# A change to a kernel

A Trainium2 kernel in Tile. Each change is traced through the code before it is run; then its result is given, and at the end why.

## The inputs

From the reference program:

~~~python
D_MODEL = 1024
BATCH = 1
SEQ = 512
DEPTH = 1
GRID_W = 64
CTX_LEN = 256
EPS = 1e-6
N_MOD = 6
SGU_WIDTH = 1024
SGU_CHUNK = 128
SGU_GROUPS = 8
SGU_GROUP_DIM = SGU_WIDTH // SGU_GROUPS
GLA_HEADS = 4
GLA_KEY_DIM = D_MODEL // 2
GLA_VAL_DIM = D_MODEL
GLA_HEAD_K = GLA_KEY_DIM // GLA_HEADS
GLA_HEAD_V = GLA_VAL_DIM // GLA_HEADS
GLA_RANK = 16
GLA_GATE_NORMALIZER = 16.0
GLA_CHUNK = 64
D_FF = 2816
CONV_K = 3
IN_SPLITS = (SGU_WIDTH, SGU_WIDTH, GLA_KEY_DIM, GLA_VAL_DIM, D_MODEL, D_MODEL, GLA_KEY_DIM, GLA_VAL_DIM, 2 * GLA_RANK)
D_IN = sum(IN_SPLITS)
OFF_KVG = sum(IN_SPLITS[:6])
kernel_name = "hybrid_sgu_gla_convglu_prefix_dit"
_drawn_inputs = setup_inputs
def setup_inputs(seed: int = 0) -> dict:
    key = jax.random.key(seed)
    ks = jax.random.split(key, 32)
    def nrm(k, shape, scale):
        return jax.random.normal(k, shape, jnp.float32) * scale
    def gain(k, shape):
        return 1.0 + nrm(k, shape, 0.1)
    D = D_MODEL
    return {
        "x": nrm(ks[0], (BATCH, SEQ, D), 1.0),
        "c": nrm(ks[1], (BATCH, D), 1.0),
        "ctx": nrm(ks[2], (BATCH, CTX_LEN, D), 1.0),
        "c_ctx": nrm(ks[3], (D,), 1.0),
        "w_ada": nrm(ks[4], (DEPTH, D, N_MOD * D), 0.5 * D ** -0.5),
        "b_ada": nrm(ks[5], (DEPTH, N_MOD * D), 0.01),
        "norm1_g": gain(ks[6], (DEPTH, D)),
        "norm2_g": gain(ks[7], (DEPTH, D)),
        "w_in": nrm(ks[8], (DEPTH, D, D_IN), D ** -0.5),
        "sgu_ln_g": gain(ks[9], (DEPTH, SGU_WIDTH)),
        "sgu_ln_b": nrm(ks[10], (DEPTH, SGU_WIDTH), 0.01),
        "sgu_w": nrm(ks[11], (DEPTH, SGU_GROUPS, SGU_CHUNK, SGU_CHUNK), 0.5 * SGU_CHUNK ** -0.5),
        "sgu_b": gain(ks[12], (DEPTH, SGU_GROUPS, SGU_CHUNK)),
        "gla_w2": nrm(ks[13], (DEPTH, 2, GLA_RANK, GLA_KEY_DIM), GLA_RANK ** -0.5),
        "gla_b2": nrm(ks[14], (DEPTH, 2, GLA_KEY_DIM), 0.1),
        "gla_norm_g": gain(ks[15], (DEPTH, GLA_VAL_DIM)),
        "w_br_a": nrm(ks[16], (DEPTH, SGU_WIDTH, D), SGU_WIDTH ** -0.5),
        "w_br_b": nrm(ks[17], (DEPTH, GLA_VAL_DIM, D), GLA_VAL_DIM ** -0.5),
        "w_o": nrm(ks[18], (DEPTH, D, D), D ** -0.5),
        "ffn_w_up": nrm(ks[19], (DEPTH, D, 2 * D_FF), D ** -0.5),
        "ffn_conv_w": nrm(ks[20], (DEPTH, CONV_K, CONV_K, D_FF), 1.0 / CONV_K),
        "ffn_conv_b": nrm(ks[21], (DEPTH, D_FF), 0.01),
        "ffn_w_down": nrm(ks[22], (DEPTH, D_FF, D), D_FF ** -0.5),
        "final_norm_g": gain(ks[23], (D,)),
    }
def setup_inputs(seed=0):
    import zlib
    import numpy as np
    out = dict(_drawn_inputs(seed))
    spreads = {}
    factors = {'ctx': 4.032,
     'c_ctx': 6.136,
     'b_ada': 5.034,
     'sgu_ln_g': 8.0,
     'sgu_ln_b': 64.0,
     'sgu_b': 4.652,
     'gla_w2': 2.708,
     'gla_b2': 8.0,
     'gla_norm_g': 5.028,
     'ffn_conv_b': 31.983}
    for name, (base, spread) in spreads.items():
        noise = np.random.default_rng([zlib.crc32(name.encode()), seed]).standard_normal(out[name].shape)
        drawn = base * np.exp(spread * noise) if base else spread * noise
        out[name] = __import__('jax').numpy.asarray(drawn.astype(out[name].dtype))
    for name, factor in factors.items():
        out[name] = (out[name] * factor).astype(out[name].dtype)
    return out
~~~

## The kernel

This version passes the check below. Parts that the changes do not touch are left out, as marked.

~~~python
from contextlib import ExitStack
import concourse.bass as bass
import concourse.tile as tile
from concourse import mybir
from concourse.masks import make_identity
from concourse._compat import with_exitstack
F32 = mybir.dt.float32
F32R = mybir.dt.float32r
BF16 = mybir.dt.bfloat16
U32 = mybir.dt.uint32
AF = mybir.ActivationFunctionType
ALU = mybir.AluOpType
AX = mybir.AxisListType
P = 128
D = 1024
S = 512
LC = 256
KT = 8
NH = 4
FF = 2816
FT = 22
GW = 64
EPS = 1e-6
O_U, O_VS, O_Q, O_R, O_GA, O_GB, O_K, O_V, O_LR = 0, 1024, 2048, 2560, 3584, 4608, 5632, 6144, 7168
HEAP = 44
LATE = 27
AHEAD = 3
@with_exitstack
def backbone_kernel(
    stack: ExitStack,
    tc: tile.TileContext,
    x, c, ctx, c_ctx, w_ada, b_ada, norm1_g, norm2_g, w_in, sgu_ln_g, sgu_ln_b, sgu_w, sgu_b,
    gla_w2, gla_b2, gla_norm_g, w_br_a, w_br_b, w_o, ffn_w_up, ffn_conv_w, ffn_conv_b,
    ffn_w_down, final_norm_g, out,
):
    nc = tc.nc
    V, A, G, T = nc.vector, nc.scalar, nc.gpsimd, nc.tensor
    cp = stack.enter_context(tc.tile_pool(name="cp", bufs=1))
    wp = stack.enter_context(tc.tile_pool(name="wp", bufs=5))
    hp = stack.enter_context(tc.tile_pool(name="hp", bufs=HEAP))
    lp = stack.enter_context(tc.tile_pool(name="lp", bufs=LATE))
    sp = stack.enter_context(tc.tile_pool(name="sp", bufs=8))
    pm = stack.enter_context(tc.tile_pool(name="pm", bufs=4, space=bass.MemoryType.PSUM))
    pg = stack.enter_context(tc.tile_pool(name="pg", bufs=4, space=bass.MemoryType.PSUM))
    cnt = [0]
    def nm(s):
        cnt[0] += 1
        return f"{s}_{cnt[0]}"
    def heap(shape, dt=F32, s="h"):
        return hp.tile(shape, dt, tag="h", name=nm(s))
    def late(shape, dt=F32, s="l"):
        return lp.tile(shape, dt, tag="l", name=nm(s))
    def small(n, s="s"):
        return sp.tile([P, n], F32, tag=f"sm{n}", name=nm(s))
    def mm():
        return pm.tile([P, 512], F32, tag="mm", name=nm("mm"))
    def gl():
        return pg.tile([P, 512], F32, tag="gl", name=nm("gl"))
    def const(shape, s, dt=F32):
        return cp.tile(shape, dt, tag=s, name=s)
    dma = nc.sync.dma_start
    ident = const([P, P], "ident")
    make_identity(nc, ident)
    ones = const([P, P], "ones")
    G.memset(ones, 1.0)
    maskf = const([P, P], "maskf")
    G.affine_select(out=maskf, in_=ones, pattern=[[1, P]], base=0, channel_multiplier=-1,
                    compare_op=ALU.is_ge, fill=0.0)
    maskb = const([P, P], "maskb")
    G.affine_select(out=maskb, in_=ones, pattern=[[-1, P]], base=0, channel_multiplier=1,
                    compare_op=ALU.is_ge, fill=0.0)
    eps_t = const([P, 1], "eps_t")
    G.memset(eps_t, EPS)
    one_t = const([P, 1], "one_t")
    G.memset(one_t, 1.0)
    masks = (maskf.bitcast(U32), maskb.bitcast(U32))
    r8 = lambda ap: ap.rearrange("(a p) -> a p", p=P)
    adma = nc.scalar.dma_start
    A.preload_act_table_set("natural_log_exp_and_others")
    rows_a = late([72, P], s="rows")
    for o, ap in ((0, c[0]), (8, c_ctx), (16, norm1_g[0]), (24, b_ada[0])):
        adma(rows_a[o:o + ap.shape[0] // P, :], r8(ap))
    def tok_load(ap, n, pool):
        tiles = []
        for t in range(n):
            pair = [pool([P, 512], s="xin") for _ in range(2)]
            for hf in range(2):
                dma(pair[hf], ap[t * P:(t + 1) * P, hf * 512:(hf + 1) * 512])
            tiles.append(pair)
        return tiles
    xin = tok_load(x[0], 4, heap)
    specs = []
    def w_cols(w, c0, n=P, k0=0, kn=KT):
        specs.append((w[k0 * P:(k0 + kn) * P, c0:c0 + n].rearrange("(k p) c -> p k c", p=P), kn, n))
    wi = w_in[0]
    FIRST = [(O_LR, 32), (O_K, P), (O_Q, P), (O_K + P, P), (O_Q + P, P)]
    for h in range(NH):
        if h >= 2:
            w_cols(wi, O_K + h * P)
            w_cols(wi, O_Q + h * P)
        w_cols(wi, O_V + h * 256, 256, 0, 4)
        w_cols(wi, O_V + h * 256, 256, 4, 4)
    for q in range(4):
        w_cols(wi, O_VS + q * 256, 256, 0, 4)
        w_cols(wi, O_VS + q * 256, 256, 4, 4)
    for j in range(KT):
        w_cols(wi, O_U + j * P)
    for j in range(KT):
        w_cols(wi, O_GA + j * P)
        w_cols(w_br_a[0], j * P)
    for j in range(KT):
        w_cols(wi, O_R + j * P)
    for j in range(KT):
        w_cols(wi, O_GB + j * P)
        w_cols(w_br_b[0], j * P)
    for q in range(4):
        w_cols(w_o[0], q * 256, 256, 0, 4)
        w_cols(w_o[0], q * 256, 256, 4, 4)
    for f in range(FT):
        w_cols(ffn_w_up[0], f * P)
        w_cols(ffn_w_up[0], FF + f * P)
    for half in range(2):
        for k in range(FT // 2):
            w_cols(ffn_w_down[0], half * 512, 512, 2 * k, 2)
    raws, splits = {}, {}
    pos = [0, 0, 0]
    def stream_load(upto):
        while pos[0] < min(upto, len(specs)):
            i = pos[0]
            ap, kn, n = specs[i]
            raw = wp.tile([P, kn, n], F32, tag="raw", name=nm("raw"), bufs=4)
            dma(raw, ap)
            raws[i] = raw
            pos[0] += 1
    def stream_split(upto):
        while pos[1] < min(upto, len(specs)):
            i = pos[1]
            stream_load(i + 1)
            _, kn, n = specs[i]
            raw = raws.pop(i)
            wh = wp.tile([P, kn, n], F32R, tag="wh", name=nm("wh"))
            wl = wp.tile([P, kn, n], F32R, tag="wl", name=nm("wl"))
            A.copy(wh, raw)
            V.tensor_tensor(wl, raw, wh.bitcast(F32), op=ALU.subtract)
            splits[i] = (wh, wl)
            pos[1] += 1
    def weights():
        i = pos[2]
        pos[2] += 1
        stream_split(i + 2)
        stream_load(i + 1 + AHEAD)
        return splits.pop(i)
    NG = 4
    KG = KT // NG
    CG = KG * P
    fw = []
    for i, (c0, n) in enumerate(FIRST):
        wn = 96 if n == 32 else n
        raw = const([P, KT, n], "raw0") if i == 0 else wp.tile([P, KT, n], F32, tag="raw", name=nm("raw"), bufs=4)
        fw.append((raw, wp.tile([P, KT, wn], F32R, tag="wh", name=nm("wh")),
                   wp.tile([P, KT, wn], F32R, tag="wl", name=nm("wl"))))
    def ada_load(g):
        wa = []
        for kp in range(4):
            for kind in range(2):
                t_ = late([P, 2, CG], s="wa")
                c0 = kind * D + g * CG
                dma(t_, w_ada[0, kp * 256:(kp + 1) * 256, c0:c0 + CG].rearrange("(k p) c -> p k c", p=P))
                wa.append(t_)
        return wa
    def first_load(g):
        for (raw, _, _), (c0, n) in zip(fw, FIRST):
            dma(raw[:, g * KG:(g + 1) * KG, :],
                wi[g * CG:(g + 1) * CG, c0:c0 + n].rearrange("(k p) c -> p k c", p=P))
    was = {0: ada_load(0)}
    first_load(0)
    was[1] = ada_load(1)
    first_load(1)
    rows_b = late([40, P], s="rows")
    for o, ap in ((0, norm2_g[0]), (8, sgu_ln_g[0]), (16, sgu_ln_b[0]), (24, gla_norm_g[0])):
        G.dma_start(rows_b[o:o + 8, :], r8(ap))
    G.dma_start(rows_b[32:40, :], gla_b2[0].rearrange("d (h p) -> (d h) p", p=P))
    w2r = []
    for d in range(2):
        raw = late([96, 512], s="w2r")
        G.memset(raw, 0.0)
        for m in range(3):
            G.dma_start(raw[32 * m + 16 * d:32 * m + 16 * d + 16, :], gla_w2[0, d])
        w2r.append(raw)
    bg = []
    def tick(n=1):
        for _ in range(n):
            while bg:
                try:
                    next(bg[0])
                    break
                except StopIteration:
                    bg.pop(0)
    def drain():
        while bg:
            tick()
    def split_act(src, n=512, s="a", lo_pool=heap):
        hi = heap([P, n], F32R, s=s + "h")
        lo = lo_pool([P, n], F32R, s=s + "l")
        V.tensor_copy(hi, src)
        V.tensor_tensor(lo, src, hi.bitcast(F32), op=ALU.subtract)
        return hi, lo
    def prod_cm(ps, w, acts, c0=0, n=512):
        wh, wl = w
        for k in range(KT):
            ah, al = acts[k]
            for i, (a, b) in enumerate(((wh, ah), (wh, al), (wl, ah))):
                T.matmul(ps, a[:, k, :], b[:, c0:c0 + n], start=(k == 0 and i == 0),
                         stop=(k == KT - 1 and i == 2))
    def prod_tm(ps, w2, acts, t):
        for k in range(KT):
            wh, wl = w2[k // 4]
            ah, al = acts[k]
            for i, (a, b) in enumerate(((ah, wh), (ah, wl), (al, wh))):
                T.matmul(ps, a[:, t * P:(t + 1) * P], b[:, k % 4, :], start=(k == 0 and i == 0),
                         stop=(k == KT - 1 and i == 2))
    def rstd_of(ss, n, dim):
        r = small(n, "rstd")
        A.activation(r, ss, AF.Sqrt, bias=eps_t, scale=1.0 / dim)
        V.reciprocal(r, r)
        return r
    def columns(rows, n, name):
        ps = mm()
        T.transpose(ps[:, :n], rows, ident[:n, :n])
        cols_ = const([P, n], name)
        V.tensor_copy(cols_, ps[:, :n])
        return cols_
    vec_a = columns(rows_a, 72, "vec_a")
    cT, n1g, bada = vec_a[:, 0:16], vec_a[:, 16:24], vec_a[:, 24:72]
    warm = mm()
    for i in range(10):
        T.matmul(warm[:, :256], ones, ident.unsqueeze(1).to_broadcast([P, 2, P]), start=True, stop=True)
    wsb = small(1, "warm")
    V.tensor_copy(wsb, warm[:, 0:1])
    sg = small(16, "sg")
    A.activation(sg, cT, AF.Exp, scale=-1.0)
    V.tensor_scalar(sg, sg, 1.0, None, op0=ALU.add)
    V.reciprocal(sg, sg)
    cs = const([P, KT, 32], "cs")
    V.memset(cs, 0.0)
    V.tensor_tensor(cs[:, :, 0], cT[:, 0:8], sg[:, 0:8], op=ALU.mult)
    V.tensor_tensor(cs[:, :, 1], cT[:, 8:16], sg[:, 8:16], op=ALU.mult)
    def rstd_ln(ss, n, dim):
        v, r, t_ = small(n, "v"), small(n, "r"), small(n, "t")
        V.tensor_scalar(v, ss, 1.0 / dim, EPS, op0=ALU.mult, op1=ALU.add)
        A.activation(r, v, AF.Ln)
        A.activation(r, r, AF.Exp, scale=-0.5)
        V.tensor_tensor(t_, r, r, op=ALU.mult)
        V.scalar_tensor_tensor(t_, t_, -0.5, v, op0=ALU.mult, op1=ALU.mult)
        V.scalar_tensor_tensor(r, t_, 1.5, r, op0=ALU.add, op1=ALU.mult)
        return r
    def norm_in(tiles, n):
        ss = small(2 * n, "ss")
        for t in range(n):
            for hf in range(2):
                junk = heap([P, 512], BF16, s="junk")
                ia = A.activation(junk, tiles[t][hf], AF.Square, accum_out=ss[:, hf * n + t:hf * n + t + 1])
        V.tensor_tensor(ss[:, 0:n], ss[:, 0:n], ss[:, n:2 * n], op=ALU.add)
        rs = rstd_ln(ss[:, 0:n], n, D)
        for hf in range(2):
            for t in range(n):
                if t % 3 == 2:
                    A.mul(tiles[t][hf], tiles[t][hf], rs[:, t:t + 1])
                else:
                    iv = V.tensor_scalar(tiles[t][hf], tiles[t][hf], rs[:, t:t + 1], None, op0=ALU.mult)
        return ia, iv
    ia, iv = norm_in(xin, 4)
    selm = const([P, 4], "selm")
    for i in range(4):
        V.tensor_tensor(selm[:, i:i + 1], ident[:, 32 * (i // 2) + i % 2:32 * (i // 2) + i % 2 + 1],
                        ident[:, 64 + 32 * (i // 2) + i % 2:64 + 32 * (i // 2) + i % 2 + 1], op=ALU.add)
    bsc1 = const([P, 8], "bsc1")
    V.tensor_scalar(bsc1, bada[:, 8:16], 1.0, None, op0=ALU.add)
    am, bm_ = const([P, KT, 2], "am"), const([P, KT, 2], "bm")
    def first_split(g):
        ks = slice(g * KG, (g + 1) * KG)
        for raw, wh, wl in fw:
            if raw.shape[2] == 32:
                for m in range(3):
                    cm = slice(32 * m, 32 * m + 32)
                    A.copy(wh[:, ks, cm], raw[:, ks, :])
                    V.tensor_tensor(wl[:, ks, cm], raw[:, ks, :], wh[:, ks, cm].bitcast(F32), op=ALU.subtract)
            else:
                A.copy(wh[:, ks, :], raw[:, ks, :])
                V.tensor_tensor(wl[:, ks, :], raw[:, ks, :], wh[:, ks, :].bitcast(F32), op=ALU.subtract)
    hx, hc = [], []
    def ada_group(g, wa):
        xps = []
        for k in range(g * KG, (g + 1) * KG):
            ps = (mm, gl)[g > 0]()
            for t in range(4):
                T.transpose(ps[:, t * P:(t + 1) * P], xin[t][k // 4][:, (k % 4) * P:(k % 4 + 1) * P], ident)
            xps.append(ps)
        aps = gl()
        for kp in range(4):
            for kk in range(2):
                for kind in range(2):
                    j = kind + 2 * kk
                    T.matmul(aps[32 * j:32 * j + 32, :CG], cs[:, 2 * kp + kk, :], wa[2 * kp + kind][:, kk, :],
                             start=(kp == 0), stop=(kp == 3), tile_position=(0, 32 * j))
        asb = heap([P, CG], s="asb")
        V.tensor_copy(asb, aps[:, :CG])
        sel = gl()
        for b in range(KG):
            T.matmul(sel[:, b * 4:b * 4 + 4], asb[:, b * P:(b + 1) * P], selm, start=True, stop=True)
        sv = sel[:, :4 * KG].rearrange("p (b k r) -> p b k r", b=KG, k=2)
        ks = slice(g * KG, (g + 1) * KG)
        V.tensor_tensor(am[:, ks, :], sv[:, :, 1, :], bsc1[:, ks].unsqueeze(2).to_broadcast([P, KG, 2]), op=ALU.add)
        V.tensor_tensor(am[:, ks, :], am[:, ks, :], n1g[:, ks].unsqueeze(2).to_broadcast([P, KG, 2]), op=ALU.mult)
        V.tensor_tensor(bm_[:, ks, :], sv[:, :, 0, :], bada[:, ks].unsqueeze(2).to_broadcast([P, KG, 2]), op=ALU.add)
        for k in range(g * KG, (g + 1) * KG):
            f = heap([P, S], s="hf")
            A.activation(f, xps[k % KG], AF.Identity, bias=bm_[:, k, 0:1], scale=am[:, k, 0:1])
            hx.append(split_act(f, S, "hx"))
    def ctx_turn(k2):
        ps = gl()
        for kk in range(2):
            k = 2 * k2 + kk
            for t in range(2):
                o = kk * 256 + t * P
                T.transpose(ps[:, o:o + P], cin[t][k // 4][:, (k % 4) * P:(k % 4 + 1) * P], ident)
        f = heap([P, 2, LC], s="hcf")
        hi = heap([P, 2, LC], F32R, s="hch")
        lo = heap([P, 2, LC], F32R, s="hcl")
        for kk in range(2):
            k = 2 * k2 + kk
            A.activation(f[:, kk, :], ps[:, kk * 256:(kk + 1) * 256], AF.Identity, bias=bm_[:, k, 1:2],
                         scale=am[:, k, 1:2])
            hc.append((hi[:, kk, :], lo[:, kk, :]))
        V.tensor_copy(hi, f)
        V.tensor_tensor(lo, f, hi.bitcast(F32), op=ALU.subtract)
    with tc.issue_after(ia.ins), tc.issue_after(iv.ins):
        first_split(0)
    ada_group(0, was.pop(0))
    fps = [mm(), mm(), mm(), mm(), gl()]
    for g in range(NG):
        if g + 2 < NG:
            was[g + 2] = ada_load(g + 2)
            first_load(g + 2)
        if g == 1:
            cin = tok_load(ctx[0], 2, late)
        if g == 2:
            norm_in(cin, 2)
        if g + 1 < NG:
            first_split(g + 1)
        for i, (raw, wh, wl) in enumerate(fw):
            if i == 3 and g + 1 < NG:
                ada_group(g + 1, was.pop(g + 1))
            if i >= 1 and g == NG - 1:
                ctx_turn(i - 1)
            n = wh.shape[2]
            for k in range(g * KG, (g + 1) * KG):
                ah, al = hx[k]
                for z, (a, b) in enumerate(((wh, ah), (wh, al), (wl, ah))):
                    T.matmul(fps[i][:n, :], a[:, k, :], b, start=(k == 0 and z == 0), stop=(k == KT - 1 and z == 2))
    vec_b = columns(rows_b, 40, "vec_b")
    n2g, lng, lnb, gng, b2 = (vec_b[:, 8 * i:8 * i + 8] for i in range(5))
    def lr_stack(dst, ps):
        V.tensor_copy(dst, ps)
        V.tensor_tensor(dst[64:96, :], ps[64:96, :], dst[64:96, :].bitcast(F32), op=ALU.subtract)
    w2s = []
    for d in range(2):
        raw = w2r[d]
        st = late([96, 512], F32R, s="w2s")
        V.tensor_copy(st, raw)
        V.tensor_tensor(st[32:64, :], raw[32:64, :], st[32:64, :].bitcast(F32), op=ALU.subtract)
        w2s.append(st)
    pmask = []
    for d in range(2):
        t_ = late([P, 4, P], s="pmask")
        G.memset(t_, 0.0)
        pmask.append(t_)
    lrx = heap([96, S], F32R, s="lrx")
    lrc = heap([96, LC], F32R, s="lrc")
    tc.keep_in_program_order(A.preload_act_table_set("natural_log_exp_and_others"))
    lr_stack(lrx, fps[0][:96, :])
    QS = float(P) ** -0.5
    kxs, qxs = {}, {}
    for i, (store, h) in enumerate(((kxs, 0), (qxs, 0), (kxs, 1), (qxs, 1))):
        t_ = heap([P, S], s="kq")
        if store is qxs:
            A.mul(t_, fps[i + 1], QS)
        else:
            V.tensor_copy(t_, fps[i + 1])
        store[h] = t_
    o_tok = []
    oss = const([P, NH, 4], "oss")
    heads = [dict() for _ in range(NH)]
    def gate_col(h):
        return ([b2[:, d * 4 + h:d * 4 + h + 1] for d in range(2)],
                [w2s[d][:, h * P:(h + 1) * P] for d in range(2)])
    def step_zc(h):
        S_ = heads[h]
        bcol, wz = gate_col(h)
        zc = gl()
        for d in range(2):
            T.matmul(zc[:, d * LC:(d + 1) * LC], wz[d], lrc, start=True, stop=True)
        l = heap([P, 2, LC], s="lc")
        m = heap([P, 2, LC], s="mc")
        for d in range(2):
            zd = zc[:, d * LC:(d + 1) * LC]
            A.activation(l[:, d, :], zd, AF.Abs, bias=bcol[d])
            V.tensor_scalar(m[:, d, :], zd, bcol[d], 0.0, op0=ALU.add, op1=ALU.min)
        A.activation(l, l, AF.Exp, scale=-1.0)
        A.activation(l, l, AF.Ln, bias=one_t)
        for d in range(2):
            suf = heap([P, LC + 1], s="suf")
            if d == 0:
                V.memset(suf[:, LC:LC + 1], 0.0)
                V.tensor_tensor_scan(suf[:, LC - 1::-1], m[:, 0, ::-1], l[:, 0, ::-1], 0.0, op0=ALU.add,
                                     op1=ALU.subtract)
                e_in = suf[:, 1:LC + 1]
            else:
                V.memset(suf[:, 0:1], 0.0)
                V.tensor_tensor_scan(suf[:, 1:LC + 1], m[:, 1, :], l[:, 1, :], 0.0, op0=ALU.add, op1=ALU.subtract)
                e_in = suf[:, 0:LC]
            A.activation(l[:, d, :], e_in, AF.Exp, scale=1.0 / 16)
        S_["ec"] = l
    def step_zx(h):
        S_ = heads[h]
        bcol, wz = gate_col(h)
        zx = []
        for d in range(2):
            z = gl()
            T.matmul(z, wz[d], lrx, start=True, stop=True)
            zx.append(z)
        lx, mx = [], []
        for d in range(2):
            l_ = heap([P, 4, P], s="lx")
            A.activation(l_, zx[d], AF.Abs, bias=bcol[d])
            m_ = heap([P, 4, P], s="mx")
            V.tensor_scalar(m_, zx[d], bcol[d], 0.0, op0=ALU.add, op1=ALU.min)
            lx.append(l_)
            mx.append(m_)
        for t_ in lx:
            A.activation(t_, t_, AF.Exp, scale=-1.0)
        for t_ in lx:
            A.activation(t_, t_, AF.Ln, bias=one_t)
        S_["dec"], S_["eq"], S_["ek"] = [], [], []
        for d in range(2):
            bc = heap([P, 4, P], s="bc")
            for i in range(4):
                r = slice(None, None, 1 if d == 0 else -1)
                V.tensor_tensor_scan(bc[:, i, r], mx[d][:, i, r], lx[d][:, i, r], 0.0, op0=ALU.add, op1=ALU.subtract)
            mid, last = (63, 127) if d == 0 else (64, 0)
            bmid, blast = bc[:, :, mid], bc[:, :, last]
            dec = small(4, "dec")
            V.tensor_tensor(dec, blast, bmid, op=ALU.subtract)
            if d == 0:
                V.tensor_tensor(dec[:, 0:3], dec[:, 0:3], bc[:, 1:4, mid], op=ALU.add)
                V.tensor_copy(dec[:, 3:4], bc[:, 0, mid:mid + 1])
            else:
                V.tensor_tensor(dec[:, 1:4], dec[:, 1:4], bc[:, 0:3, mid], op=ALU.add)
                V.tensor_copy(dec[:, 0:1], bc[:, 3, mid:mid + 1])
            V.tensor_tensor(mx[d], bc, bmid.unsqueeze(2).to_broadcast([P, 4, P]), op=ALU.subtract)
            A.activation(dec, dec, AF.Exp, scale=1.0 / 16)
            A.activation(lx[d], mx[d], AF.Exp, scale=1.0 / 16)
            A.activation(bc, mx[d], AF.Exp, scale=-1.0 / 16)
            S_["dec"].append(dec)
            S_["eq"].append(lx[d])
            S_["ek"].append(bc)
    def step_decay(h, kx, qx, kc):
        S_ = heads[h]
        v4 = lambda ap: ap.rearrange("p (i t) -> p i t", i=4)
        S_["q"], S_["k"] = [], []
        for d in range(2):
            V.tensor_tensor(S_["ek"][d], v4(kx), S_["ek"][d], op=ALU.mult)
            V.tensor_tensor(S_["eq"][d], v4(qx), S_["eq"][d], op=ALU.mult)
            S_["k"].append(S_["ek"][d])
            S_["q"].append(S_["eq"][d])
        V.tensor_tensor(S_["ec"], S_["ec"], kc.unsqueeze(1).to_broadcast([P, 2, LC]), op=ALU.mult)
    def step_transpose(h):
        S_ = heads[h]
        tp = gl()
        for d in range(2):
            for t in range(2):
# ... lines 482 to 493 left out
    def step_scores(h):
        S_ = heads[h]
        for d in range(2):
            sc = gl()
            for i in range(4):
                T.matmul(sc[:, i * P:(i + 1) * P], S_["k"][d][:, i, :], S_["q"][d][:, i, :], start=True, stop=True)
            V.copy_predicated(pmask[d], masks[d].unsqueeze(1).to_broadcast([P, 4, P]),
                              sc.rearrange("p (i t) -> p i t", i=4))
        pt = heap([P, 4, P], s="pt")
        V.tensor_tensor(pt, pmask[0], pmask[1], op=ALU.add)
        S_["pt"] = pt
    def step_s0(h):
        S_ = heads[h]
        S_["st"] = []
        for d in range(2):
            s0 = gl()
            for t in range(2):
                T.matmul(s0[:, :256], S_["kcT"][:, 2 * d + t, :], S_["vc"][:, t, :], start=(t == 0), stop=(t == 1))
            st = [heap([P, 2, 256], s="st"), heap([P, 2, 256], s="st")]
            S_["st"].append([st[i // 2][:, i % 2, :] for i in range(4)])
            f = 3 if d == 0 else 0
            A.activation(S_["st"][d][0 if d == 0 else 3], s0[:, :256], AF.Copy, scale=S_["dec"][d][:, f:f + 1])
    def step_u(h):
        S_ = heads[h]
        for n in range(3):
            for d in range(2):
                i, j = (n, n + 1) if d == 0 else (3 - n, 2 - n)
                u = gl()
                T.matmul(u[:, :256], S_["kT"][d][:, i, :], S_["vx"][i // 2][:, i % 2, :], start=True, stop=True)
                tmp = heap([P, 256], s="stt")
                V.tensor_tensor(tmp, u[:, :256], S_["st"][d][i], op=ALU.add)
                V.tensor_scalar(S_["st"][d][j], tmp, S_["dec"][d][:, i:i + 1], None, op0=ALU.mult)
    def step_o(h, part):
        S_ = heads[h]
# ... lines 528 to 542 left out
    def hook():
        if hooks:
            f = hooks.pop(0)
            f[0](*f[1:])
    kcs = {}
    def ctx_k(h, w):
        ps = mm()
        prod_cm(ps[:, :LC], w, hc, 0, LC)
        kcs[h] = heap([P, LC], s="kc")
        A.copy(kcs[h], ps[:, :LC])
    step_zx(0)
    ps = mm()
# ... lines 555 to 602 left out
    def sgu_turn(i):
        ps = gl()
        for g in range(4):
            T.transpose(ps[:, g * P:(g + 1) * P], sw[i][:, g, :], ident)
        V.tensor_copy(swT[i], ps)
    def sgu_bias(i):
        ps = gl()
        T.matmul(ps, ones, swT[i], start=True, stop=True)
        for g in range(4):
            V.scalar_tensor_tensor(sgb[i][:, g, :], ps[:, g * P:(g + 1) * P],
                                   lnb[:, 4 * i + g:4 * i + g + 1], sgb[i][:, g, :], op0=ALU.mult, op1=ALU.add)
# ... lines 614 to 617 left out
    def vs_view(q, t):
        return vraw[q][t // 2][:, t % 2, :]
    for q in range(4):
        w2 = (weights(), weights())
        vraw.append([late([P, 2, 256], s="vr") for _ in range(2)])
# ... lines 623 to 634 left out
    A.activation(var, var, AF.Sqrt, bias=eps_t, scale=1.0)
# ... lines 636 to 643 left out
    def o_scale(h):
        for t in range(4):
            ov = o_tok[h][t // 2][:, t % 2, :]
            V.tensor_scalar(ov, ov, ors[:, h, t:t + 1], None, op0=ALU.mult)
    def o_turn(h):
        for hv in range(2):
            ps = gl()
            for t in range(4):
                T.transpose(ps[:, t * P:(t + 1) * P], o_tok[h][t // 2][:, t % 2, hv * P:(hv + 1) * P], ident)
            t_ = late([P, S], s="ot")
            j = 2 * h + hv
            A.mul(t_, ps, gng[:, j:j + 1])
            o_t.append(t_)
    bc_g = {}
    cols = {}
    def ada2():
        for part in range(2):
# ... lines 661 to 696 left out
    def sgu_part(j, ug):
        ps = gl()
        for t in range(4):
            T.matmul(ps[:, t * P:(t + 1) * P], vsn[j][:, t, :], swT[j // 4][:, j % 4, :], start=True, stop=True)
        s_ = heap([P, 4, P], s="sg")
        V.scalar_tensor_tensor(s_, ps.rearrange("p (t r) -> p t r", t=4), lng[:, j:j + 1],
                               sgb[j // 4][:, j % 4, :].unsqueeze(1).to_broadcast([P, 4, P]), op0=ALU.mult, op1=ALU.add)
        V.tensor_tensor(ug, s_.rearrange("p t r -> p (t r)"), ug, op=ALU.mult)
        a_act.append(split_act(ug, s="a"))
# ... lines 706 to 708 left out
        ps = mm()
# ... lines 710 to 724 left out
        ps = mm()
# ... lines 726 to 730 left out
        ps = mm()
        prod_cm(ps, w, a_act)
        V.tensor_tensor(sga, ps, sga, op=ALU.mult)
        t1.append(sga)
        tick(2)
    for j in range(KT):
        w = weights()
        ps = mm()
# ... lines 739 to 741 left out
        V.tensor_tensor(sr, o_t[j], sr, op=ALU.mult)
        V.tensor_tensor(sr, ps, sr, op=ALU.mult)
        ob.append(split_act(sr, s="ob"))
        tick(2)
    mg = []
    for j in range(KT):
        w = weights()
        ps = mm()
        prod_cm(ps, w, hx)
        sgb_ = heap([P, S], s="sgb")
        A.activation(sgb_, ps, AF.Sigmoid)
        tick(2)
        w = weights()
        ps = mm()
        prod_cm(ps, w, ob)
        V.tensor_tensor(sgb_, ps, sgb_, op=ALU.mult)
        V.tensor_tensor(sgb_, sgb_, t1[j], op=ALU.add)
        mg.append(split_act(sgb_, s="mg", lo_pool=late))
        tick(2)
    drain()
    am2 = const([P, 8], "am2")
    V.tensor_scalar(am2, cols["sc"], 1.0, None, op0=ALU.add)
    V.tensor_tensor(am2, am2, n2g, op=ALU.mult)
    bm2 = cols["sh"]
    x1 = []
    for t in range(4):
        row = []
        for hf in range(2):
            t_ = late([P, 512], s="x1")
            dma(t_, x[0, t * P:(t + 1) * P, hf * 512:(hf + 1) * 512])
            row.append(t_)
        x1.append(row)
    crow = [late([110, P], s="crow") for _ in range(2)]
    cw = ffn_conv_w[0].rearrange("a b (f p) -> (a b f) p", p=P)
    dma(crow[0], cw[0:110])
    dma(crow[1][0:88, :], cw[110:198])
    dma(crow[1][88:110, :], r8(ffn_conv_b[0]))
    ccol = const([P, 220], "ccol")
    for i in range(2):
        ps = gl()
        T.transpose(ps[:, :110], crow[i], ident[:110, :110])
        V.tensor_copy(ccol[:, i * 110:(i + 1) * 110], ps[:, :110])
    ss2 = const([P, 4, 4], "ss2")
    h2 = [(heap([P, S], F32R, s="h2h"), heap([P, S], F32R, s="h2l")) for _ in range(KT)]
    def norm2_tok(t):
        s_ = small(1, "n2s")
        V.reduce_sum(s_, ss2[:, t, :], axis=AX.X)
        r = rstd_of(s_, 1, D)
        xs = [heap([P, 512], s="xs") for _ in range(2)]
        for hf in range(2):
            V.tensor_scalar(xs[hf], x1[t][hf], r, None, op0=ALU.mult)
        return xs
    xs_t = []
    def norm2_half(hf):
        for k2 in range(4):
            ps = gl()
            for kk in range(2):
                k = 2 * k2 + kk
                for tt in range(2):
                    o = kk * 256 + tt * P
                    T.transpose(ps[:, o:o + P], xs_t[2 * hf + tt][k // 4][:, (k % 4) * P:(k % 4 + 1) * P], ident)
            f = heap([P, 512], s="h2f")
            for kk in range(2):
                k = 2 * k2 + kk
                fk = f[:, kk * 256:(kk + 1) * 256]
                A.activation(fk, ps[:, kk * 256:(kk + 1) * 256], AF.Identity, bias=bm2[:, k:k + 1],
                             scale=am2[:, k:k + 1])
                hh, hl = (z[:, hf * 256:(hf + 1) * 256] for z in h2[k])
                V.tensor_copy(hh, fk)
                V.tensor_tensor(hl, fk, hh.bitcast(F32), op=ALU.subtract)
    for q in range(4):
        w2 = (weights(), weights())
        for t in range(4):
            ps = mm()
            prod_tm(ps[:, :256], w2, mg, t)
            xv = x1[t][q // 2][:, (q % 2) * 256:(q % 2) * 256 + 256]
            gv = bc_g["g1", q // 2][:, (q % 2) * 256:(q % 2) * 256 + 256]
            tmp = late([P, 256], s="yt")
            V.tensor_tensor(tmp, ps[:, :256], gv, op=ALU.mult)
            V.tensor_tensor(xv, xv, tmp, op=ALU.add)
            A.activation(tmp, xv, AF.Square, accum_out=ss2[:, t, q:q + 1])
            if q == 3:
                xs_t.append(norm2_tok(t))
                if t % 2 == 1:
                    norm2_half(t // 2)
    gact = []
    def conv_part(f, pa, pv):
        wcol = lambda tap: ccol[:, tap * FT + f:tap * FT + f + 1]
        a_ = heap([P, 8, GW], s="ca")
        A.copy(a_, pa)
        acc = heap([P, 8, GW], s="cacc")
        A.activation(acc, pa, AF.Identity, bias=ccol[:, 198 + f:199 + f], scale=wcol(4))
        for tap in (0, 1, 2, 3, 5, 6, 7, 8):
            dy, dx = tap // 3 - 1, tap % 3 - 1
            r0, r1 = max(0, -dy), 8 - max(0, dy)
            c0, c1 = max(0, -dx), GW - max(0, dx)
            o = acc[:, r0:r1, c0:c1]
            V.scalar_tensor_tensor(o, a_[:, r0 + dy:r1 + dy, c0 + dx:c1 + dx], wcol(tap), o, op0=ALU.mult, op1=ALU.add)
        A.activation(acc, acc, AF.Gelu)
        V.tensor_tensor(acc, acc, pv.rearrange("p (r w) -> p r w", w=GW), op=ALU.mult)
        gact.append(acc)
    for f in range(0, 2):
        pass
    ws = [weights() for _ in range(4)]
    pss = [mm() for _ in range(4)]
    for hf in range(2):
        for i in range(4):
            prod_cm(pss[i][:, hf * 256:(hf + 1) * 256], ws[i], h2, hf * 256, 256)
    conv_part(0, pss[0], pss[1])
    conv_part(1, pss[2], pss[3])
    for f in range(2, FT):
        pa = mm()
        prod_cm(pa, weights(), h2)
        pv = mm()
        prod_cm(pv, weights(), h2)
        conv_part(f, pa, pv)
    fng = []
    for hf in range(2):
        t_ = late([P, 512], s="fng")
        dma(t_, final_norm_g[hf * 512:(hf + 1) * 512].unsqueeze(0).to_broadcast([P, 512]))
        fng.append(t_)
    gs = []
    ss3 = const([P, 4, 2], "ss3")
    def down(ps, g, w, kk, t, first, last):
        gh, gl_ = g
        wh, wl = w
        for i, (a, b) in enumerate(((gh, wh), (gh, wl), (gl_, wh))):
            T.matmul(ps, a[:, t * P:(t + 1) * P], b[:, kk, :], start=(first and i == 0), stop=(last and i == 2))
    for hf in range(2):
        pss = [(mm, gl)[hf]() for _ in range(4)]
        for kc_ in range(8):
            w = weights()
            for kk in range(2):
                k = 2 * kc_ + kk
                if hf == 0:
                    gs.append(split_act(gact[k].rearrange("p r w -> p (r w)"), s="g"))
                for t in range(4):
                    down(pss[t], gs[k], w, kk, t, k == 0, False)
        wl3 = [weights() for _ in range(3)]
        if hf == 0:
            for k in range(16, 22):
                gs.append(split_act(gact[k].rearrange("p r w -> p (r w)"), s="g"))
        for t in range(4):
            for k in range(16, 22):
                down(pss[t], gs[k], wl3[(k - 16) // 2], k % 2, t, False, k == 21)
            tmp = late([P, 512], s="yt")
            V.tensor_tensor(tmp, pss[t], bc_g["g2", hf], op=ALU.mult)
            V.tensor_tensor(x1[t][hf], x1[t][hf], tmp, op=ALU.add)
            A.activation(tmp, x1[t][hf], AF.Square, accum_out=ss3[:, t, hf:hf + 1])
            if hf == 1:
                s_ = small(1, "n3s")
                V.tensor_tensor(s_, ss3[:, t, 0:1], ss3[:, t, 1:2], op=ALU.add)
                r = rstd_of(s_, 1, D)
                for z in range(2):
                    V.scalar_tensor_tensor(x1[t][z], x1[t][z], r, fng[z], op0=ALU.mult, op1=ALU.mult)
                    dma(out[0, t * P:(t + 1) * P, z * 512:(z + 1) * 512], x1[t][z])
_INS = ['x', 'c', 'ctx', 'c_ctx', 'w_ada', 'b_ada', 'norm1_g', 'norm2_g', 'w_in', 'sgu_ln_g', 'sgu_ln_b', 'sgu_w',
        'sgu_b', 'gla_w2', 'gla_b2', 'gla_norm_g', 'w_br_a', 'w_br_b', 'w_o', 'ffn_w_up', 'ffn_conv_w', 'ffn_conv_b',
        'ffn_w_down', 'final_norm_g']
_OUTS = [((1, 512, 1024), 'float32')]
def kernel(**inputs):
    import numpy as _np
    import concourse.bacc as _bacc
    import concourse.tile as _tile
    from concourse import mybir as _mybir
    from concourse.bass_utils import run_bass_kernel_spmd as _run
    nc = _bacc.Bacc("TRN2", target_bir_lowering=False, num_devices=1)
    arrays, args = {}, []
    for name in _INS:
        a = _np.ascontiguousarray(inputs[name])
        arrays[f"in_{name}_dram"] = a
        args.append(nc.dram_tensor(f"in_{name}_dram", a.shape, _mybir.dt.from_np(a.dtype), kind="ExternalInput").ap())
    for i, (shape, dtype) in enumerate(_OUTS):
        dt = _mybir.dt.from_np(_np.dtype(dtype))
        args.append(nc.dram_tensor(f"out_{i}_dram", shape, dt, kind="ExternalOutput").ap())
    with _tile.TileContext(nc) as tc:
        backbone_kernel(tc, *args)
    r = _run(nc, [arrays], core_ids=[0])
    got = tuple(r.results[0][f"out_{i}_dram"] for i in range(len(_OUTS)))
    return got[0]
~~~

## The check

Each version is built for the chip and then run in the instruction-level simulator with its race detector on. The run must end, and the outputs must be finite and agree with the reference within bounds. A version can fail by a data race, a semaphore race, a deadlock, NaN or inf, wrong values, a read of memory that it has not written, or a refusal by the build. The simulator fills memory that was never written with NaN and refuses most reads of bytes that still belong to an earlier tile. Tile gives a tile its slot at its first write; tiles of one tag take their slots in the order in which the code first writes them, while other ready work may be reordered; a deadlock over slots is found when the kernel is built. The race detector takes semaphore waits and drains, with what follows from them, as order. Queue order serves between TensorE's matmuls and transposes, except in the row-tile case below; on another engine it does not order a compute instruction's write after an earlier compute instruction's read, whatever the distance. It also counts as data races, when nothing orders them, two engines on one PSUM bank and 32-partition quadrant, reads included; two matmuls from different row tiles of one tiling mode into one bank and quadrant; and two Pool instructions in which different Q7 cores both read or both write the same 16 partitions, the cores being counted from each operand's start partition. A wait on an engine's compute instruction covers its earlier compute instructions. Most reads of SBUF or PSUM bytes last written under another tensor's name are refused, padding included.

## Change 1, to the kernel above

~~~diff
--- before.py
+++ after.py
@@ -150,9 +150,9 @@
         stream_split(i + 2)
         stream_load(i + 1 + AHEAD)
         return splits.pop(i)
-    NG = 4
-    KG = KT // NG
-    CG = KG * P
+    GROUPS = (1, 1, 2, 2, 1, 1)
+    NG = len(GROUPS)
+    G0 = [sum(GROUPS[:i]) for i in range(NG)]
     fw = []
     for i, (c0, n) in enumerate(FIRST):
         wn = 96 if n == 32 else n
@@ -161,20 +161,23 @@
                    wp.tile([P, KT, wn], F32R, tag="wl", name=nm("wl"))))
     def ada_load(g):
         wa = []
-        for kp in range(4):
+        cg = GROUPS[g] * P
+        nk = 512 // cg
+        for kp in range(KT // nk):
             for kind in range(2):
-                t_ = late([P, 2, CG], s="wa")
-                c0 = kind * D + g * CG
-                dma(t_, w_ada[0, kp * 256:(kp + 1) * 256, c0:c0 + CG].rearrange("(k p) c -> p k c", p=P))
+                t_ = late([P, nk, cg], s="wa")
+                c0 = kind * D + G0[g] * P
+                dma(t_, w_ada[0, kp * nk * P:(kp + 1) * nk * P, c0:c0 + cg].rearrange("(k p) c -> p k c", p=P))
                 wa.append(t_)
         return wa
     def first_load(g):
         for (raw, _, _), (c0, n) in zip(fw, FIRST):
-            dma(raw[:, g * KG:(g + 1) * KG, :],
-                wi[g * CG:(g + 1) * CG, c0:c0 + n].rearrange("(k p) c -> p k c", p=P))
+            dma(raw[:, 2 * g:2 * g + 2, :],
+                wi[2 * g * P:(2 * g + 2) * P, c0:c0 + n].rearrange("(k p) c -> p k c", p=P))
     was = {0: ada_load(0)}
     first_load(0)
     was[1] = ada_load(1)
+    was[2] = ada_load(2)
     first_load(1)
     rows_b = late([40, P], s="rows")
     for o, ap in ((0, norm2_g[0]), (8, sgu_ln_g[0]), (16, sgu_ln_b[0]), (24, gla_norm_g[0])):
@@ -224,8 +227,8 @@
         A.activation(r, ss, AF.Sqrt, bias=eps_t, scale=1.0 / dim)
         V.reciprocal(r, r)
         return r
-    def columns(rows, n, name):
-        ps = mm()
+    def columns(rows, n, name, bank=mm):
+        ps = bank()
         T.transpose(ps[:, :n], rows, ident[:n, :n])
         cols_ = const([P, n], name)
         V.tensor_copy(cols_, ps[:, :n])
@@ -278,7 +281,7 @@
     V.tensor_scalar(bsc1, bada[:, 8:16], 1.0, None, op0=ALU.add)
     am, bm_ = const([P, KT, 2], "am"), const([P, KT, 2], "bm")
     def first_split(g):
-        ks = slice(g * KG, (g + 1) * KG)
+        ks = slice(2 * g, 2 * g + 2)
         for raw, wh, wl in fw:
             if raw.shape[2] == 32:
                 for m in range(3):
@@ -290,32 +293,37 @@
                 V.tensor_tensor(wl[:, ks, :], raw[:, ks, :], wh[:, ks, :].bitcast(F32), op=ALU.subtract)
     hx, hc = [], []
     def ada_group(g, wa):
+        ng = GROUPS[g]
+        k0, cg = G0[g], ng * P
+        nk = 512 // cg
         xps = []
-        for k in range(g * KG, (g + 1) * KG):
+        for k in range(k0, k0 + ng):
             ps = (mm, gl)[g > 0]()
             for t in range(4):
                 T.transpose(ps[:, t * P:(t + 1) * P], xin[t][k // 4][:, (k % 4) * P:(k % 4 + 1) * P], ident)
             xps.append(ps)
         aps = gl()
-        for kp in range(4):
-            for kk in range(2):
-                for kind in range(2):
-                    j = kind + 2 * kk
-                    T.matmul(aps[32 * j:32 * j + 32, :CG], cs[:, 2 * kp + kk, :], wa[2 * kp + kind][:, kk, :],
-                             start=(kp == 0), stop=(kp == 3), tile_position=(0, 32 * j))
-        asb = heap([P, CG], s="asb")
-        V.tensor_copy(asb, aps[:, :CG])
+        for k in range(KT):
+            for kind in range(2):
+                j = kind + 2 * (k % 2)
+                T.matmul(aps[32 * j:32 * j + 32, :cg], cs[:, k, :], wa[2 * (k // nk) + kind][:, k % nk, :],
+                         start=(k < 2), stop=(k >= KT - 2), tile_position=(0, 32 * j))
+        asb = heap([P, cg], s="asb")
+        ia = V.tensor_copy(asb, aps[:, :cg])
+        if g == 0:
+            with tc.issue_after(ia.ins):
+                first_split(0)
         sel = gl()
-        for b in range(KG):
+        for b in range(ng):
             T.matmul(sel[:, b * 4:b * 4 + 4], asb[:, b * P:(b + 1) * P], selm, start=True, stop=True)
-        sv = sel[:, :4 * KG].rearrange("p (b k r) -> p b k r", b=KG, k=2)
-        ks = slice(g * KG, (g + 1) * KG)
-        V.tensor_tensor(am[:, ks, :], sv[:, :, 1, :], bsc1[:, ks].unsqueeze(2).to_broadcast([P, KG, 2]), op=ALU.add)
-        V.tensor_tensor(am[:, ks, :], am[:, ks, :], n1g[:, ks].unsqueeze(2).to_broadcast([P, KG, 2]), op=ALU.mult)
-        V.tensor_tensor(bm_[:, ks, :], sv[:, :, 0, :], bada[:, ks].unsqueeze(2).to_broadcast([P, KG, 2]), op=ALU.add)
-        for k in range(g * KG, (g + 1) * KG):
+        sv = sel[:, :4 * ng].rearrange("p (b k r) -> p b k r", b=ng, k=2)
+        ks = slice(k0, k0 + ng)
+        V.tensor_tensor(am[:, ks, :], sv[:, :, 1, :], bsc1[:, ks].unsqueeze(2).to_broadcast([P, ng, 2]), op=ALU.add)
+        V.tensor_tensor(am[:, ks, :], am[:, ks, :], n1g[:, ks].unsqueeze(2).to_broadcast([P, ng, 2]), op=ALU.mult)
+        V.tensor_tensor(bm_[:, ks, :], sv[:, :, 0, :], bada[:, ks].unsqueeze(2).to_broadcast([P, ng, 2]), op=ALU.add)
+        for k in range(k0, k0 + ng):
             f = heap([P, S], s="hf")
-            A.activation(f, xps[k % KG], AF.Identity, bias=bm_[:, k, 0:1], scale=am[:, k, 0:1])
+            A.activation(f, xps[k - k0], AF.Identity, bias=bm_[:, k, 0:1], scale=am[:, k, 0:1])
             hx.append(split_act(f, S, "hx"))
     def ctx_turn(k2):
         ps = gl()
@@ -334,31 +342,32 @@
             hc.append((hi[:, kk, :], lo[:, kk, :]))
         V.tensor_copy(hi, f)
         V.tensor_tensor(lo, f, hi.bitcast(F32), op=ALU.subtract)
-    with tc.issue_after(ia.ins), tc.issue_after(iv.ins):
-        first_split(0)
     ada_group(0, was.pop(0))
     fps = [mm(), mm(), mm(), mm(), gl()]
     for g in range(NG):
-        if g + 2 < NG:
-            was[g + 2] = ada_load(g + 2)
-            first_load(g + 2)
-        if g == 1:
+        k0, ng = G0[g], GROUPS[g]
+        if g + 3 < NG:
+            was[g + 3] = ada_load(g + 3)
+            if g < 2:
+                first_load(g + 2)
+        if g == 2:
             cin = tok_load(ctx[0], 2, late)
-        if g == 2:
+        if g == 3:
             norm_in(cin, 2)
-        if g + 1 < NG:
-            first_split(g + 1)
+        if g in (1, 2, 3):
+            first_split(g)
         for i, (raw, wh, wl) in enumerate(fw):
-            if i == 3 and g + 1 < NG:
+            if i == (1 if ng == 1 else 3) and g + 1 < NG:
                 ada_group(g + 1, was.pop(g + 1))
             if i >= 1 and g == NG - 1:
                 ctx_turn(i - 1)
             n = wh.shape[2]
-            for k in range(g * KG, (g + 1) * KG):
+            for k in range(k0, k0 + ng):
                 ah, al = hx[k]
                 for z, (a, b) in enumerate(((wh, ah), (wh, al), (wl, ah))):
                     T.matmul(fps[i][:n, :], a[:, k, :], b, start=(k == 0 and z == 0), stop=(k == KT - 1 and z == 2))
-    vec_b = columns(rows_b, 40, "vec_b")
+        if g == 3:
+            vec_b = columns(rows_b, 40, "vec_b", gl)
     n2g, lng, lnb, gng, b2 = (vec_b[:, 8 * i:8 * i + 8] for i in range(5))
     def lr_stack(dst, ps):
         V.tensor_copy(dst, ps)
@@ -861,40 +870,56 @@
         dma(t_, final_norm_g[hf * 512:(hf + 1) * 512].unsqueeze(0).to_broadcast([P, 512]))
         fng.append(t_)
     gs = []
-    ss3 = const([P, 4, 2], "ss3")
-    def down(ps, g, w, kk, t, first, last):
+    ss3 = const([P, 4, 3], "ss3")
+    xg = []
+    def down(ps, g, w, kk, t, c0, n, first, last):
         gh, gl_ = g
         wh, wl = w
         for i, (a, b) in enumerate(((gh, wh), (gh, wl), (gl_, wh))):
-            T.matmul(ps, a[:, t * P:(t + 1) * P], b[:, kk, :], start=(first and i == 0), stop=(last and i == 2))
+            T.matmul(ps, a[:, t * P:(t + 1) * P], b[:, kk, c0:c0 + n], start=(first and i == 0),
+                     stop=(last and i == 2))
+    TAIL = 6
+    def out_step(pv, hf, t, c0, n, part):
+        tmp = late([P, n], s="yt")
+        xv = x1[t][hf][:, c0:c0 + n]
+        V.tensor_tensor(tmp, pv, bc_g["g2", hf][:, c0:c0 + n], op=ALU.mult)
+        V.tensor_tensor(xv, xv, tmp, op=ALU.add)
+        A.activation(tmp, xv, AF.Square, accum_out=ss3[:, t, part:part + 1])
+    V.memset(ss3, 0.0)
     for hf in range(2):
-        pss = [(mm, gl)[hf]() for _ in range(4)]
-        for kc_ in range(8):
+        if hf == 0:
+            pss = [[(mm(), 0, 512)] for _ in range(4)]
+        else:
+            pss = [[(gl(), 0, 512)] for _ in range(3)] + [[(gl(), 0, 256), (mm(), 256, 256)]]
+        for kc_ in range((FT - TAIL) // 2):
             w = weights()
             for kk in range(2):
                 k = 2 * kc_ + kk
                 if hf == 0:
                     gs.append(split_act(gact[k].rearrange("p r w -> p (r w)"), s="g"))
                 for t in range(4):
-                    down(pss[t], gs[k], w, kk, t, k == 0, False)
-        wl3 = [weights() for _ in range(3)]
+                    for ps, c0, n in pss[t]:
+                        down(ps[:, :n], gs[k], w, kk, t, c0, n, k == 0, False)
+        wl3 = [weights() for _ in range(TAIL // 2)]
         if hf == 0:
-            for k in range(16, 22):
+            for k in range(FT - TAIL, FT):
                 gs.append(split_act(gact[k].rearrange("p r w -> p (r w)"), s="g"))
         for t in range(4):
-            for k in range(16, 22):
-                down(pss[t], gs[k], wl3[(k - 16) // 2], k % 2, t, False, k == 21)
-            tmp = late([P, 512], s="yt")
-            V.tensor_tensor(tmp, pss[t], bc_g["g2", hf], op=ALU.mult)
-            V.tensor_tensor(x1[t][hf], x1[t][hf], tmp, op=ALU.add)
-            A.activation(tmp, x1[t][hf], AF.Square, accum_out=ss3[:, t, hf:hf + 1])
-            if hf == 1:
+            for i, (ps, c0, n) in enumerate(pss[t]):
+                for k in range(FT - TAIL, FT):
+                    down(ps[:, :n], gs[k], wl3[(k - FT + TAIL) // 2], k % 2, t, c0, n, False, k == FT - 1)
+                out_step(ps[:, :n], hf, t, c0, n, hf + i)
+            if hf == 0:
+                xg.append(late([P, 512], s="xg"))
+                V.tensor_tensor(xg[t], x1[t][0], fng[0], op=ALU.mult)
+            else:
                 s_ = small(1, "n3s")
-                V.tensor_tensor(s_, ss3[:, t, 0:1], ss3[:, t, 1:2], op=ALU.add)
+                V.reduce_sum(s_, ss3[:, t, :], axis=AX.X)
                 r = rstd_of(s_, 1, D)
-                for z in range(2):
-                    V.scalar_tensor_tensor(x1[t][z], x1[t][z], r, fng[z], op0=ALU.mult, op1=ALU.mult)
-                    dma(out[0, t * P:(t + 1) * P, z * 512:(z + 1) * 512], x1[t][z])
+                A.mul(xg[t], xg[t], r)
+                adma(out[0, t * P:(t + 1) * P, 0:512], xg[t])
+                V.scalar_tensor_tensor(x1[t][1], x1[t][1], r, fng[1], op0=ALU.mult, op1=ALU.mult)
+                dma(out[0, t * P:(t + 1) * P, 512:1024], x1[t][1])
 _INS = ['x', 'c', 'ctx', 'c_ctx', 'w_ada', 'b_ada', 'norm1_g', 'norm2_g', 'w_in', 'sgu_ln_g', 'sgu_ln_b', 'sgu_w',
         'sgu_b', 'gla_w2', 'gla_b2', 'gla_norm_g', 'w_br_a', 'w_br_b', 'w_o', 'ffn_w_up', 'ffn_conv_w', 'ffn_conv_b',
         'ffn_w_down', 'final_norm_g']
~~~

### Trace

1. Hunks in order.
 - Constants: `GROUPS = (1, 1, 2, 2, 1, 1)`, NG=6, G0 = 0,1,2,4,6,7 replace NG=4, KG=2.
 - `ada_load`: late tiles `[P, nk, cg]`, tag "l". `first_load` now indexes fixed pairs `2 * g:2 * g + 2`.
 - `was[2]` is loaded before the loop.
 - `columns` takes a `bank` argument (mm or gl).
 - `first_split` uses pair slices.
 - `ada_group` has a variable width. `first_split(0)` moves inside it under `issue_after` of the asb copy.
 - Main loop: new load, split and ctx schedule. `vec_b` goes to a gl bank at g==3.
 - Tail: ss3 becomes `[P, 4, 3]` and is zeroed. Token block 3 of half 1 is split over a gl and an mm bank. New late tiles "xg" appear, and `adma` stores half the output.

2. `ada_load` shapes. For one block, cg=128, nk=4, `range(2)` over kp, two kinds: 4 tiles `[P, 4, 128]` of 2048 bytes. For two blocks, cg=256, nk=2: 8 tiles `[P, 2, 256]`, also 2048 bytes. Source rows `kp * nk * P:(kp + 1) * nk * P` are 512 or 256 rows, and `rearrange` gives k = nk. Columns start at `kind * D + G0[g] * P`; the last group is 896..1023 and 1920..2047. All in bounds, with no growth of the slot.

3. Does the order of `wa` match its readers? It is appended kp-major then kind, and read as `wa[2 * (k // nk) + kind][:, k % nk, :]`. For nk=4, k=5: index 2+kind, row block 1, which is rows 640..767, the k=5 block. For nk=2, k=5: index 4+kind, block 1, rows 640..767 again. With k=7 the indices top out at 3 and 7, lengths 4 and 8. They match.

4. The aps accumulation. `j = kind + 2 * (k % 2)`: k=0 opens quadrants 0 and 1, k=1 opens 2 and 3, each with `start=(k < 2)`. The Trainium skill's PSUM page says a first matmul clears the bits of the bank on the quadrants it writes, so the four column tiles stay independent. k=2..7 accumulate, with stop at 6 and 7. Quadrants hold (kind 0 even, kind 1 even, kind 0 odd, kind 1 odd), exactly what `selm` adds: rows 32·kind+r and 64+32·kind+r. `asb` copies `aps[:, :cg]`, written in all 128 partitions.

5. sel and the broadcasts. sel gets 4 columns per block, 4·ng in total, and each is a single start/stop matmul, so clearing the bits loses nothing. `sv` is `b=ng, k=2`, and `ks` has ng columns, so shapes agree. `xps[k - k0]` indexes 0..ng-1. hx is appended k=0; 1; 2,3; 4,5; 6; 7, in order.

6. Are weights split before use? Raw pairs are loaded: 0 and 1 before the loop, then `if g < 2: first_load(g + 2)` gives pair 2 at g=0 and pair 3 at g=1. Splits: pair 0 inside `ada_group(0)`, pair 1 at g=1, pair 2 at g=2, pair 3 at g=3. Uses: g=0 k0, g=1 k1 (pair 0); g=2 k2,k3 (pair 1); g=3 k4,k5 (pair 2); g=4 k6, g=5 k7 (pair 3). Every pair is written earlier in the code, and Tile's tracked dependency carries the wait.

7. Are the hx and ada tiles ready? `ada_group(g + 1)` runs in turn g at i==1 when ng is 1, else at i==3, so hx for turn g+1 exists. `was` keys: 0,1,2 before, `was[g + 3]` at g=0,1,2 gives 3,4,5; each is popped once. The fps flags go over k=0 to k=7 once per i: one start, one stop.

8. Context. `cin` loads at g=2, `norm_in(cin, 2)` runs at g=3, and `ctx_turn` runs at g=5. By then `ada_group(5)` (turn 4) has written am and bm for k=7. hc is appended in k order 0..7.

9. Can late slots (27) deadlock? First writes: rows_a 1, was0 4, was1 4, was2 8, rows_b 1, w2r 2, total 20. was3's eight make 28, so one release is needed: rows_a frees after `vec_a`. was4 reaches 32, needing 5: rows_a plus was0, freed by `ada_group(0)`. was5 and cin reach 40, needing 13: those five, was1 (turn 0) and four of was2 (turn 1). Every releaser precedes its waiter in the code, and none needs a DMA queued behind the waiter: `ada_group(2)` needs only xin and was2, issued before the loop, plus constants. No cycle.

10. PSUM mm slots. vec_a, warm and one xps precede fps[0..3], which then hold all four to the end of the loop. A mid-loop `vec_b` on mm would have waited on them, but the call passes `gl`. The xps of group 0 is freed by its activation, before fps[3] needs the slot.

11. PSUM gl slots. fps[4] takes its slot at turn 0, i==4, after `ada_group(1)`. A two-block group then has fps[4], two xps and aps: four. sel waits for aps, which is freed by the asb copy; that copy waits for nothing in sel. vec_b comes after the i loop of turn 3 and is freed by its copy. `vec_b` is assigned once, before `n2g, lng, ...` read it. ctx_turn cycles through the three other slots.

12. `issue_after(ia.ins)`: ia is local, a VectorE copy, so the edge ties the subtracts behind it. The asb copy depends on aps, cs and wa, never on a split, so there is no cycle. The edge carries no sync, so does any data wait disappear with the removed outer block? The removed edges were ordering only; the raw, wh and wl accesses retain their own tracked dependencies.

13. Tail, half 0: four mm tiles with (0,512), 8 trips of two k, then k=16..21, using 11 weights as before. `(k - FT + TAIL) // 2` gives 0,0,1,1,2,2. Half 1: blocks 0..2 on gl, block 3 on gl columns 0..255 plus an mm tile holding 256 columns. They are separate banks, with start at k=0 for each piece and stop at k=21. The mm slot is released by half 0's `out_step` read, coded earlier. `b[:, kk, c0:c0 + n]` picks 256..511 for the second piece, matching `bc_g` and `xv` slices.

14. ss3: part = hf + i is 0, 1, and 2 only for block 3. Blocks 0..2 read column 2 in `reduce_sum(s_, ss3[:, t, :])`: a read of unwritten bytes? `V.memset(ss3, 0.0)` writes all twelve columns first, which closes it. The sum is the squares of all 1024 columns.

15. Output. `xg[t]` = x1[t][0]·fng[0] is written by VectorE at half 0 after that block's final residual add. `A.mul(xg[t], xg[t], r)` has a `[P,1]` scale, legal on ScalarE. The `adma` store covers columns 0..511, the sync store 512..1023: disjoint and complete. Late slots here: x1 8, fng 2, xg 4, g1/g2 rows at most 4, plus yt: under 27.

16. Space: ss3 goes from 32 to 48 bytes per partition; no other tag or slot grows. The full total cannot be formed because consts are left out, but growth is at most one padding step. PSUM remains 4+4 banks. ada2, step_o, step_transpose and step_zx's surrounding calls, left out in part, are not altered by the diff.

17. Weighing: no fault found. The riskiest new items are the late-slot order with three groups prefetched, closed by `ada_group(0, was.pop(0))` freeing was0 before was4, and ss3's column 2, closed by the memset. The forecast is that the version passes.

Verdict before the run: it passes the check (chance of passing: 88 in 100).

### Result

The version deadlocked.

~~~text
DeadlockException: Deadlock detected!
Tile gl_1363_7970 (needed by I-7972, InstTensorTensor from kernel.py::209) is waiting for a slot of tag 'h' of pool 'hp' (bufs=44); all of that tag's slots are held by cacc_1280_7605, gh_1290_7633, gh_1292_7649, gh_1297_7671, gh_1299_7687, gh_1304_7709, gh_1306_7725, gh_1311_7747, gh_1313_7763, gh_1318_7785, gh_1320_7801, gh_1325_7823, gh_1327_7839, gh_1332_7861, gh_1334_7877, gh_1339_7899, gh_1341_7915, gh_1352_7949, gh_1354_7953, gh_1356_7957, gh_1358_7961, gh_1360_7965, gh_1362_7969, gl_1291_7634, gl_1293_7650, gl_1298_7672, gl_1300_7688, gl_1305_7710, gl_1307_7726, gl_1312_7748, gl_1314_77 [cut]
Tile wh_1386_8182 (needed by I-8184, InstTensorCopy from kernel.py::143) is waiting for a slot of tag 'wh' of pool 'wp' (bufs=5); all of that tag's slots are held by wh_1346_7937, wh_1349_7943, wh_1377_8074, wh_1380_8110, wh_1383_8146.
Tile mm_1376_8073 (needed by I-8092, InstMatmult from kernel.py::879) is waiting for a slot of tag 'mm' of pool 'pm' (bufs=4); all of that tag's slots are held by mm_1283_7623, mm_1284_7624, mm_1285_7625, mm_1286_7626.
Tile raw_1394_8258 (needed by I-8259, InstDMACopy from kernel.py::132) is waiting for a slot of tag 'raw' of pool 'wp' (bufs=4); all of that tag's slots are held by raw_1382_8114, raw_1385_8150, raw_1388_8186, raw_1391_8222.
If the tiles on a line above must be live at the same time, raise bufs= for their tag or give some of them another tag.
  line 942, in kernel: with _tile.TileContext(nc) as tc:
~~~

## Trying a fix

The 'h' line has one waiter, `gl_1363`, the low part of `gs[21]`. Its 44 slots, a list cut in print, count out as `cacc_1280` (`gact[21]`), 22 high parts and 21 low parts; 45 are needed. The old code got a slot back because half 1 ran wholly on `gl` banks, so its products could finish with `gs[0]` before half 0 ended. The change's `(mm(), 256, 256)` makes `gs[0]`'s last reader need `mm_1376`. Its line shows `mm_1283` to `mm_1286`, half 0's sums, which end only with `gs[21]`: a cycle. The 'wh' and 'raw' lines are streams backed up behind it. The repair tried here supplies a slot that does not depend on half 1. The late pool has one, which keeps the split bank and avoids enlarging SBUF through `HEAP`.

~~~diff
--- before.py
+++ after.py
@@ -904,5 +904,6 @@
         if hf == 0:
             for k in range(FT - TAIL, FT):
-                gs.append(split_act(gact[k].rearrange("p r w -> p (r w)"), s="g"))
+                gs.append(split_act(gact[k].rearrange("p r w -> p (r w)"), s="g",
+                                    lo_pool=late if k == FT - 1 else heap))
         for t in range(4):
             for i, (ps, c0, n) in enumerate(pss[t]):
~~~

Splitting block k holds k + 24 heap tiles: 44 at k=20, and 44 at k=21 with its low part in late. Half 0 can then finish and free the mm banks. Late already carried x1's eight, mg's eight low parts and a yt; now mg's eight are gone, against fng's two, xg's four and this one, so 16 replaces 17. The pools do not grow. Remaining risk is a numeric or race fault that the build's stop hid. Chance of passing: 88 in 100.

The patched version passed the check.

The run confirms that one `h` slot freed of half 1 is enough: it passed, though not on a chip. The patch cures the fault and keeps the split bank and every overlap of the change. It gives up one late slot, and tag `h` still peaks at all 44 slots while blocks 20 and 21 are split. The late count above, 16 for 17, leaves out the `bc_g` tiles, whose allocation is among the lines left out; that the late pool holds them as well rests on the run. Raising `HEAP` to 45 is another place, if SBUF has room, which no run tested.

## Why change 1 failed

The rule: a slot comes back only after its tile's last access, so a phase that lacks one slot can end only if whatever frees it can run first. Before the change `[(mm, gl)[hf]() for _ in range(4)]` protected these lines: half 1 opened on banks that half 0 does not hold.

On a chip. The build stops while the instructions are being ordered, so no program exists and nothing reaches a chip.

The trace in hindsight. Step 13 failed: "The mm slot is released by half 0's `out_step` read, coded earlier." It took code order as enough and never asked whether half 0 could end without half 1 having begun. Comparing `split_act`'s default `lo_pool=heap` and `HEAP = 44` with the old choice of banks would have shown the dependence.

Step 16 added to the miss: "no other tag or slot grows" speaks of tile sizes, while no step counted how long heap tiles live in the tail. Step 15 counted only late slots there. Step 17 therefore ranked the late prefetch and ss3 as riskiest. Step 9's late count (28, 32, 40) stands on recount. The patched version leaves both of those items as they were and passes.

To carry over. When a change moves part of a later phase into slots that an earlier phase still holds, count every tag live at that boundary, including the source of the last split, and check whether the earlier phase relied on the later one starting early to free a slot.
